# A change to a kernel

A Trainium2 kernel in Tile. Each change is traced through the code before it is run; then its result is given, and at the end why.

## The inputs

From the reference program:

~~~python
D_MODEL = 1024
BATCH = 1
SEQ = 512
DEPTH = 2
CHUNK = 64
QBLOCK = 128
N_A = DEPTH // 2
N_B = DEPTH - N_A
FOX_HEADS = 16
FOX_HEAD_DIM = 64
FOX_WIDTH = FOX_HEADS * FOX_HEAD_DIM
MLA_HEADS = 16
MLA_NOPE = 128
MLA_ROPE = 64
MLA_V = 128
KV_LORA = 256
Q_LORA = 768
ROPE_THETA = 10000.0
D_FF = 2816
CONV_W = 3
EPS = 1e-6
kernel_name = 'hybrid_fox_mla_yoco_convffn'
_drawn_inputs = setup_inputs
def setup_inputs(seed: int = 0) -> dict:
    key = jax.random.key(seed)
    ks = jax.random.split(key, 24)
    f32 = jnp.float32
    res = (2.0 * DEPTH) ** -0.5
    def nrm(k, shape, scale):
        return jax.random.normal(k, shape, f32) * scale
    def gain(k, shape):
        return 1.0 + 0.02 * jax.random.normal(k, shape, f32)
    w_fox_in = jnp.concatenate([
        nrm(ks[2], (N_A, D_MODEL, 3 * FOX_WIDTH), D_MODEL ** -0.5),
        nrm(ks[3], (N_A, D_MODEL, FOX_HEADS), 0.1 * D_MODEL ** -0.5)], axis=-1)
    return {
        'x': jax.random.normal(ks[0], (BATCH, SEQ, D_MODEL), f32),
        'fox_norm': gain(ks[1], (N_A, D_MODEL)),
        'w_fox_in': w_fox_in,
        'b_fox_f': jax.random.uniform(ks[4], (N_A, FOX_HEADS), f32, 1.0, 6.0),
        'w_fox_out': nrm(ks[5], (N_A, FOX_WIDTH, D_MODEL), FOX_WIDTH ** -0.5 * res),
        'kv_in_norm': gain(ks[6], (D_MODEL,)),
        'w_dkv': nrm(ks[7], (D_MODEL, KV_LORA + MLA_ROPE), D_MODEL ** -0.5),
        'kv_norm': gain(ks[8], (KV_LORA,)),
        'w_uk': nrm(ks[9], (KV_LORA, MLA_HEADS * MLA_NOPE), KV_LORA ** -0.5),
        'w_uv': nrm(ks[10], (KV_LORA, MLA_HEADS * MLA_V), KV_LORA ** -0.5),
        'mla_norm': gain(ks[11], (N_B, D_MODEL)),
        'w_dq': nrm(ks[12], (N_B, D_MODEL, Q_LORA), D_MODEL ** -0.5),
        'q_norm': gain(ks[13], (N_B, Q_LORA)),
        'w_uq': nrm(ks[14], (N_B, Q_LORA, MLA_HEADS * (MLA_NOPE + MLA_ROPE)), Q_LORA ** -0.5),
        'w_mla_out': nrm(ks[15], (N_B, MLA_HEADS * MLA_V, D_MODEL), (MLA_HEADS * MLA_V) ** -0.5 * res),
        'ffn_norm': gain(ks[16], (DEPTH, D_MODEL)),
        'w_ffn_in': nrm(ks[17], (DEPTH, D_MODEL, 2 * D_FF), D_MODEL ** -0.5),
        'ffn_conv_w': nrm(ks[18], (DEPTH, CONV_W, 2 * D_FF), CONV_W ** -0.5),
        'ffn_conv_b': nrm(ks[19], (DEPTH, 2 * D_FF), 0.01),
        'w_ffn_out': nrm(ks[20], (DEPTH, D_FF, D_MODEL), D_FF ** -0.5 * res),
        'final_norm': gain(ks[21], (D_MODEL,)),
    }
def setup_inputs(seed=0):
    import zlib
    import numpy as np
    out = dict(_drawn_inputs(seed))
    spreads = {}
    factors = {'fox_norm': 8.0,
     'kv_in_norm': 8.0,
     'kv_norm': 8.0,
     'mla_norm': 8.0,
     'q_norm': 8.0,
     'ffn_norm': 4.981,
     'ffn_conv_b': 8.0,
     'final_norm': 2.744}
    for name, (base, spread) in spreads.items():
        noise = np.random.default_rng([zlib.crc32(name.encode()), seed]).standard_normal(out[name].shape)
        drawn = base * np.exp(spread * noise) if base else spread * noise
        out[name] = __import__('jax').numpy.asarray(drawn.astype(out[name].dtype))
    for name, factor in factors.items():
        out[name] = (out[name] * factor).astype(out[name].dtype)
    return out
~~~

## The kernel

This version passes the check below.

~~~python
from contextlib import ExitStack
import concourse.bass as bass
import concourse.tile as tile
from concourse import mybir
from concourse._compat import with_exitstack
F32 = mybir.dt.float32
F32R = mybir.dt.float32r
AF = mybir.ActivationFunctionType
ALU = mybir.AluOpType
AX = mybir.AxisListType
PSUM = bass.MemoryType.PSUM
DRAM = bass.MemoryType.DRAM
P = 128
S = 512
NT = S // P
D = 1024
KD = D // P
DEPTH = 2
FH, FD = 16, 64
MH, MN, MR, MV = 16, 128, 64, 128
KVL, QL = 256, 768
KQ = QL // P
KL = KVL // P
DFF = 2816
KF = DFF // P
EPS = 1e-6
NEG = -1e38
BIG = 3e38
FSCALE = FD ** -0.5
MSCALE = (MN + MR) ** -0.5
G_FOX, G_FFN, G_KVIN, G_MLA, G_KV, G_Q, G_FIN, G_N = 0, 8, 24, 32, 40, 42, 48, 56
C_ID, C_MF, C_MM, C_COS, C_SIN, C_U, C_N = 0, 128, 640, 1152, 1664, 2176, 2688
VCH = (0, 384, 768, 1040)
FOX_FILL = {12: (4, (0,) * 4), 13: ((0, 0, 1, 1), (1,) * 4), 14: ((0, 1, 2, 2), (2,) * 4), 15: ((2,), (3,) * 7)}
MLA_FILL = {13: ((), ((0, 6),)), 14: (((0, 6),), ((0, 2), (1, 1))), 15: (((0, 1), (1, 2)), ((1, 5),))}
FIN_POOL = (6, 7)
ROPE_POOL = (0,)
@with_exitstack
def tile_kernel(ctx, tc, xT_d, gains_d, bf_d, const_d, conv_d, wv_d, wq_d, wk_d, wfo_d,
                wdq_d, wdkv_d, wuqn_d, wuqr_d, wuk_d, wuv_d, wmo_d, wfi_d, wfu_d, out_d):
    nc = tc.nc
    v, a, g, pe = nc.vector, nc.scalar, nc.gpsimd, nc.tensor
    cp = ctx.enter_context(tc.tile_pool(name="cp", bufs=1))
    wp = ctx.enter_context(tc.tile_pool(name="wp", bufs=2))
    bp = ctx.enter_context(tc.tile_pool(name="bp", bufs=3))
    ps = ctx.enter_context(tc.tile_pool(name="ps", bufs=3, space=PSUM))
    dp = ctx.enter_context(tc.tile_pool(name="dp", bufs=1, space=DRAM))
    cnt = [0]
    def T(pool, shape, dt, tag, bufs=None):
        cnt[0] += 1
        kw = {} if bufs is None else {"bufs": bufs}
        return pool.tile(shape, dt, tag=tag, name=f"{tag}_{cnt[0]}", **kw)
    def acc():
        return T(ps, [P, 512], F32, "acc", 3)
    def att():
        return T(ps, [P, 512], F32, "att", 5)
    def r2():
        return T(cp, [P, 512], F32, "r2", 3)
    def big(k, name):
        return T(bp, [P, 8, 2, S], F32R, "big", 3)[:, :k]
    def f(ap):
        return ap.bitcast(F32)
    def mm3(out, w, x, start, stop):
        (wh, wl), (xh, xl) = w, x
        pe.matmul(out, wh, xh, start=start, stop=False)
        pe.matmul(out, wh, xl, start=False, stop=False)
        pe.matmul(out, wl, xh, start=False, stop=stop)
    def load_w(src, shape, gain=None, eng=None, into=None):
        n = 1
        for s in shape[1:]:
            n *= s
        raw = T(wp, [P, 1024], F32, "raw", 3)[:, :n]
        nc.sync.dma_start(raw, src)
        if gain is not None:
            k, c = gain
            r3 = raw.rearrange("p (k c) -> p k c", c=n // k)
            g.tensor_tensor(out=r3, in0=r3, in1=c.unsqueeze(2).to_broadcast([P, k, n // k]), op=ALU.mult)
        if into is None:
            into = T(wp, [P, 1024], F32R, "whi", 2), T(wp, [P, 1024], F32R, "wlo", 2)
        hi, lo = (t[:, :n] for t in into)
        a.copy(hi, raw)
        (eng or v).tensor_tensor(out=lo, in0=raw, in1=f(hi), op=ALU.subtract)
        names = " ".join(f"d{i}" for i in range(len(shape) - 1))
        kw = {f"d{i}": shape[i + 1] for i in range(len(shape) - 1)}
        pat = f"p ({names}) -> p {names}"
        return hi.rearrange(pat, **kw), lo.rearrange(pat, **kw)
    gains = cp.tile([P, G_N], F32, name="gains")
    nc.scalar.dma_start(gains, gains_d)
    def gain(base, k):
        return gains[:, base + k:base + k + 1]
    xT = cp.tile([P, KD, S], F32, name="xT")
    idf = cp.tile([P, P], F32, name="idf")
    nc.gpsimd.dma_start(idf, const_d[:, C_ID:C_ID + P])
    bfb = cp.tile([P, FH], F32, name="bfb")
    nc.gpsimd.dma_start(bfb, bf_d)
    ones = cp.tile([P, P], F32, name="ones")
    v.memset(ones, 1.0)
    ones_r = cp.tile([P, P], F32R, name="ones_r")
    v.tensor_copy(ones_r, ones)
    mhalf = cp.tile([P, NT], F32, name="mhalf")
    v.memset(mhalf, -0.5)
    warm = cp.tile([P, 2], F32, name="warm")
    a.activation(warm, ones[:, 0:2], AF.Ln)
    class Squares:
        def __init__(self):
            self.sum = None
        def add(self, x_ap, eng):
            sq = r2()
            if eng is a:
                a.activation(sq, x_ap, AF.Square)
            else:
                eng.tensor_tensor(out=sq, in0=x_ap, in1=x_ap, op=ALU.mult)
            if self.sum is None:
                self.sum = sq
            else:
                g.tensor_tensor(out=self.sum, in0=self.sum, in1=sq, op=ALU.add)
    def rstd_of(parts_, n, tiles=range(NT), pt=None):
        pt = att() if pt is None else pt
        m = len(tiles)
        for j, t_ in enumerate(parts_):
            for c, i in enumerate(tiles):
                pe.matmul(pt[:, 2 * c:2 * c + 2], t_[:, i * P:(i + 1) * P], ones[:, 0:2], start=(j + c == 0),
                          stop=(j == len(parts_) - 1 and c == m - 1))
        r = T(cp, [P, NT], F32, "rstd", 3)[:, :m]
        v.tensor_scalar(out=r, in0=pt[:, 0:2 * m].rearrange("p (t two) -> p t two", two=2)[:, :, 0],
                        scalar1=1.0 / n, scalar2=EPS, op0=ALU.mult, op1=ALU.add)
        g.tensor_tensor(out=r, in0=r, in1=mhalf[:, :m], op=ALU.pow)
        return r
    def bcast_ps(r, m=NT):
        rh = T(cp, [P, NT], F32R, "rh", 2)[:, :m]
        rl = T(cp, [P, NT], F32, "rl", 2)[:, :m]
        v.tensor_copy(rh, r)
        v.tensor_tensor(out=rl, in0=r, in1=f(rh), op=ALU.subtract)
        pt = att()[:, :m * P]
        for j, part in enumerate((f(rh), rl)):
            d = T(cp, [P, 512], F32R, "r2", 3)[:, :m * P]
            for i in range(m):
                v.tensor_scalar(out=d[:, i * P:(i + 1) * P], in0=idf, scalar1=part[:, i:i + 1], scalar2=None, op0=ALU.mult)
            pe.matmul(pt, ones_r, d, start=(j == 0), stop=(j == 1))
        return pt
    def bcast(r, R=None):
        pt = bcast_ps(r)
        if R is None:
            R = T(cp, [P, S], F32, "R", 1)
        a.copy(R, pt)
        return R
    def split_x(dst, k, src, gn):
        if gn is None:
            a.copy(dst[:, k, 0, :], src)
            v.tensor_tensor(out=dst[:, k, 1, :], in0=src, in1=f(dst[:, k, 0, :]), op=ALU.subtract)
        else:
            a.activation(dst[:, k, 0, :], src, AF.Copy, scale=gn)
            v.scalar_tensor_tensor(out=dst[:, k, 1, :], in0=src, scalar=gn, in1=f(dst[:, k, 0, :]),
                                   op0=ALU.mult, op1=ALU.subtract)
    def parts(t, k, sl=slice(None)):
        return t[:, k, 0, sl], t[:, k, 1, sl]
    def attn_scores(p_pool, passes, mask):
        nm = T(p_pool, [P, NT], F32, "nm", 2)
        l = T(p_pool, [P, NT], F32, "l", 2)
        es = []
        for i in range(NT):
            n = (i + 1) * P
            s_ps = att()
            mms = passes(i, n)
            for j, (lt, rt) in enumerate(mms):
                pe.matmul(s_ps[:, :n], lt, rt, start=(j == 0), stop=(j == len(mms) - 1))
            e = T(p_pool, [P, n], F32, f"e{i}", 2)
            v.tensor_tensor_reduce(out=e, in0=s_ps[:, :n], in1=mask[:, S - n:], scale=-1.0, scalar=BIG,
                                   op0=ALU.add, op1=ALU.min, accum_out=nm[:, i:i + 1])
            a.activation(e, e, AF.Exp, scale=-1.0, bias=nm[:, i:i + 1], accum_out=l[:, i:i + 1])
            es.append(e)
        rl = T(p_pool, [P, NT], F32, "rl", 2)
        v.reciprocal(rl, l)
        for i in range(NT):
            v.tensor_scalar(out=es[i], in0=es[i], scalar1=rl[:, i:i + 1], scalar2=None, op0=ALU.mult)
        return es
    def attn_pT(p_pool, es):
        out = []
        for j in range(NT):
            w = S - j * P
            pt = att()
            for i in range(j, NT):
                pe.transpose(out=pt[:, (i - j) * P:(i - j + 1) * P], in_=es[i][:, j * P:(j + 1) * P], identity=idf)
            hi = T(p_pool, [P, w], F32R, f"pth{j}", 1)
            lo = T(p_pool, [P, w], F32R, f"ptl{j}", 1)
            a.copy(hi, pt[:, :w])
            v.tensor_tensor(out=lo, in0=pt[:, :w], in1=f(hi), op=ALU.subtract)
            out.append((hi, lo))
        return out
    def out_tile(pt, loads, nk, src):
        k = 0
        for load, kn in loads:
            wh, wl = load()
            for kk in range(kn):
                mm3(pt, (wh[:, kk, :], wl[:, kk, :]), src(k), k == 0, k == nk - 1)
                k += 1
                yield
    def out_proj(tile_of, gbase):
        xs = big(KD, "xs")
        squares = Squares()
        for d in range(KD):
            pt, steps = tile_of(d)
            for _ in steps:
                pass
            v.tensor_tensor(out=xT[:, d, :], in0=pt, in1=xT[:, d, :], op=ALU.add)
            split_x(xs, d, xT[:, d, :], None if gbase is None else gain(gbase, d))
            squares.add(xT[:, d, :], a if d == KD - 1 else g)
        return xs, squares
    class Rstd:
        def __init__(self, squares):
            self.squares, self.step, self.R, self.todo = squares, 0, None, []
        def after(self, evacuate):
            if self.R is None:
                self.todo.append(evacuate)
                if self.step == 0:
                    self.r = rstd_of([self.squares.sum], D)
                else:
                    self.R = bcast(self.r)
                    for e in self.todo:
                        e(self.R)
                self.step += 1
            else:
                evacuate(self.R)
    def ffn(layer, xs, squares, gbase):
        with tc.tile_pool(name=f"ffn{layer}", bufs=1, reuse_waits="tile") as fp:
            conv = T(fp, [P, KF, 2, 4], F32, "conv", 1)
            nc.gpsimd.dma_start(conv, conv_d[layer])
            act = [big(8, "act0"), big(8, "act1"), T(fp, [P, KF - 16, 2, S], F32R, "act2", 1)]
            rstd = Rstd(squares)
            cs = {}
            def evacuate(j, b, pt, R):
                u = T(fp, [P, S], F32, "u", 3)
                v.tensor_tensor(out=u, in0=pt, in1=R, op=ALU.mult)
                cw = conv[:, j, b, :]
                c = cs[b] = T(fp, [P, S], F32, f"c{b}", 2)
                a.activation(c, u, AF.Identity, scale=cw[:, 2:3], bias=cw[:, 3:4])
                for s in (1, 2):
                    v.scalar_tensor_tensor(out=c[:, s:], in0=u[:, :S - s], scalar=cw[:, 2 - s:3 - s],
                                           in1=c[:, s:], op0=ALU.mult, op1=ALU.add)
                if b == 1:
                    sg = T(fp, [P, S], F32, "sg", 2)
                    a.activation(sg, cs[0], AF.Silu)
                    v.tensor_tensor(out=sg, in0=sg, in1=cs[1], op=ALU.mult)
                    split_x(act[j // 8], j % 8, sg, None)
            for j in range(KF):
                for b in range(2):
                    wh, wl = load_w(wfi_d[layer, j, b], [P, KD, P])
                    pt = acc()
                    for k in range(KD):
                        mm3(pt, (wh[:, k, :], wl[:, k, :]), parts(xs, k), k == 0, k == KD - 1)
                    rstd.after(lambda R, j=j, b=b, pt=pt: evacuate(j, b, pt, R))
            chunks = ((0, 8), (8, 8), (16, 6))
            def load(d, c):
                k0, kn = chunks[c]
                return load_w(wfu_d[layer, d, :, k0 * P:(k0 + kn) * P], [P, kn, P])
            def src(k):
                return parts(act[k // 8], k % 8)
            def tile_of(d):
                pt = acc()
                return pt, out_tile(pt, [(lambda c=c: load(d, c), chunks[c][1]) for c in range(3)], KF, src)
            if layer < DEPTH - 1:
                return out_proj(tile_of, gbase)
            squares = Squares()
            for d in range(KD - 1):
                pt, steps = tile_of(d)
                for _ in steps:
                    pass
                v.tensor_tensor(out=xT[:, d, :], in0=pt, in1=xT[:, d, :], op=ALU.add)
                squares.add(xT[:, d, :], g)
            d, H = KD - 1, S // 2
            pts = [acc()[:, :H] for _ in range(2)]
            tail = r2()
            def half(c, w, h, k0=0, k1=8):
                for kk in range(k0, min(k1, chunks[c][1])):
                    k = chunks[c][0] + kk
                    xh, xl = src(k)
                    sl = slice(h * H, (h + 1) * H)
                    mm3(pts[h], (w[0][:, kk, :], w[1][:, kk, :]), (xh[:, sl], xl[:, sl]), k == 0, k == KF - 1)
            def add(h):
                sl = slice(h * H, (h + 1) * H)
                v.tensor_tensor(out=xT[:, d, sl], in0=pts[h], in1=xT[:, d, sl], op=ALU.add)
                a.activation(tail[:, sl], xT[:, d, sl], AF.Square)
            def factors(h):
                return rstd_of([squares.sum, tail], D, tiles=range(h * NT // 2, (h + 1) * NT // 2))
            def spread(r):
                R = bcast_ps(r, NT // 2)
                Rs = r2()[:, :H]
                a.copy(Rs, R)
                return R, Rs
            def finish(h, R, Rs):
                sl = slice(h * H, (h + 1) * H)
                for i in range(0, KD, 2):
                    o = T(fp, [P, 2, H], F32, "o", 6)
                    for e in range(2):
                        if i + e in FIN_POOL:
                            g.tensor_tensor(out=o[:, e, :], in0=xT[:, i + e, sl], in1=Rs, op=ALU.mult)
                            a.activation(o[:, e, :], o[:, e, :], AF.Copy, scale=gain(G_FIN, i + e))
                        else:
                            v.scalar_tensor_tensor(out=o[:, e, :], in0=xT[:, i + e, sl], scalar=gain(G_FIN, i + e),
                                                   in1=R, op0=ALU.mult, op1=ALU.mult)
                    nc.sync.dma_start(out_d[i:i + 2, :, sl].rearrange("d p t -> p d t"), o)
            w = load(d, 0)
            half(0, w, 0)
            half(0, w, 1)
            ws = [load(d, c) for c in (1, 2)]
            half(1, ws[0], 0)
            half(2, ws[1], 0)
            add(0)
            half(1, ws[0], 1, 0, 4)
            r = factors(0)
            half(1, ws[0], 1, 4, 8)
            half(2, ws[1], 1, 0, 1)
            R = spread(r)
            half(2, ws[1], 1, 1, 6)
            add(1)
            r = factors(1)
            finish(0, *R)
            finish(1, *spread(r))
    with tc.tile_pool(name="fx", bufs=1, reuse_waits="tile") as fp:
        mask = T(fp, [P, S], F32, "mask", 1)
        xraw = big(KD, "xraw")
        V = T(bp, [P, NT, FH, 2 * FD], F32R, "big", 3)
        squares = Squares()
        def load_v(c, kp):
            if c == 2:
                nc.sync.dma_start(xT[:, 2 * kp, :], xT_d[2 * kp])
            w = load_w(wv_d[c][kp], [P, 2, VCH[c + 1] - VCH[c]])
            if c == 2:
                nc.sync.dma_start(xT[:, 2 * kp + 1, :], xT_d[2 * kp + 1])
            return w
        def mm_v(c, kp, w, pts):
            n = VCH[c + 1] - VCH[c]
            for kk in range(2):
                k = 2 * kp + kk
                if c == 2:
                    split_x(xraw, k, xT[:, k, :], gain(G_FOX, k))
                    squares.add(xT[:, k, :], v if k % 2 else a)
                for t in range(NT):
                    xh, xl = parts(xraw, k, slice(t * P, (t + 1) * P))
                    o = pts[t][:, :n]
                    pe.matmul(o, xh, w[0][:, kk, :], start=(k == 0), stop=False)
                    pe.matmul(o, xh, w[1][:, kk, :], start=False, stop=False)
                    pe.matmul(o, xl, w[0][:, kk, :], start=False, stop=(k == KD - 1))
        def split_v(c, pts, rs):
            h0, h1 = VCH[c] // FD, min(VCH[c + 1], D) // FD
            for t in range(NT):
                vs = pts[t][:, :(h1 - h0) * FD].rearrange("p (h d) -> p h d", d=FD)
                vh = V[:, t, h0:h1, 0:FD]
                a.activation(vh, vs, AF.Copy, scale=rs[:, t:t + 1])
                v.scalar_tensor_tensor(out=V[:, t, h0:h1, FD:2 * FD], in0=vs, scalar=rs[:, t:t + 1], in1=f(vh),
                                       op0=ALU.mult, op1=ALU.subtract)
        def forget(pts, rs):
            z = T(fp, [P, NT, FH], F32, "z", 1)
            zn = T(fp, [P, NT, FH], F32, "zn", 1)
            for t in range(NT):
                v.scalar_tensor_tensor(out=z[:, t, :], in0=pts[t][:, D - VCH[2]:VCH[3] - VCH[2]],
                                       scalar=rs[:, t:t + 1], in1=bfb, op0=ALU.mult, op1=ALU.add)
            v.tensor_scalar(out=zn, in0=z, scalar1=-1.0, scalar2=None, op0=ALU.mult)
            v.tensor_tensor(out=zn, in0=z, in1=zn, op=ALU.max)
            a.activation(zn, zn, AF.Exp, scale=-1.0)
            a.activation(zn, zn, AF.Ln, bias=1.0)
            v.tensor_scalar(out=z, in0=z, scalar1=0.0, scalar2=None, op0=ALU.min)
            v.tensor_tensor(out=z, in0=z, in1=zn, op=ALU.subtract)
            return z
        cum_d = dp.tile([2, FH, 4, S], F32R, name="cum_d")
        def cumulate(z):
            cps = att()
            for t in range(NT):
                pe.matmul(cps[0:FH, t * P:S], z[:, t, :], U[:, 0:S - t * P], start=(t == 0), stop=(t == NT - 1))
            chi = T(fp, [P, S], F32R, "ptl0", 1)[0:FH]
            clo = T(fp, [P, S], F32R, "m1", 2)[0:FH]
            a.copy(chi, cps[0:FH, :])
            v.tensor_tensor(out=clo, in0=cps[0:FH, :], in1=f(chi), op=ALU.subtract)
            for r, src in ((0, chi), (1, clo)):
                nc.gpsimd.dma_start(cum_d[0, :, r, :], src)
                neg = T(fp, [P, S], F32R, "m2", 2)[0:FH]
                v.tensor_scalar(out=neg, in0=f(src), scalar1=-1.0, scalar2=None, op0=ALU.mult)
                nc.gpsimd.dma_start(cum_d[1, :, 2 + r, :], neg)
        def normalise(ks):
            for k in ks:
                t_ = r2()
                v.tensor_tensor(out=t_, in0=xT[:, k, :], in1=R, op=ALU.mult)
                split_x(xn, k, t_, gain(G_FOX, k))
        steps = [(c, kp) for c in (2, 0, 1) for kp in range(KD // 2)]
        w = load_v(*steps[0])
        U = T(fp, [P, S], F32, "e3", 2)
        nc.gpsimd.dma_start(U, const_d[:, C_U:C_U + S])
        nc.gpsimd.dma_start(mask, const_d[:, C_MF:C_MF + S])
        cst = T(fp, [P, S], F32R, "pth0", 1)[0:FH]
        v.memset(cst.bitcast(F32), 1.0)
        for r in (2, 3):
            nc.gpsimd.dma_start(cum_d[0, :, r, :], cst)
            nc.gpsimd.dma_start(cum_d[1, :, r - 2, :], cst)
        for i, (c, kp) in enumerate(steps):
            if kp == 0:
                pts = [acc() if t < (1 if c == 0 else 2) else att() for t in range(NT)]
            w_next = load_v(*steps[i + 1]) if i + 1 < len(steps) else None
            mm_v(c, kp, w, pts)
            w = w_next
            if (c, kp) == (2, 3):
                pts2 = pts
            elif (c, kp) == (0, 0):
                rs = rstd_of([squares.sum], D, pt=pts2[3][:, 504:512])
                split_v(2, pts2, rs)
                z = forget(pts2, rs)
            elif (c, kp) == (0, 1):
                R = bcast(rs)
                xn = big(KD, "xn")
            elif (c, kp) == (0, 2):
                cumulate(z)
            elif (c, kp) == (0, 3):
                split_v(0, pts, rs)
            elif c == 1:
                normalise((2 * kp, 2 * kp + 1))
        split_v(1, pts, rs)
        oT = big(KD, "oT")
        qs, ks = {}, {}
        def proj_q(j):
            wh, wl = load_w(wq_d[j], [P, KD, P], eng=g)
            pt = acc()
            for k in range(KD):
                mm3(pt, (wh[:, k, :], wl[:, k, :]), parts(xn, k), k == 0, k == KD - 1)
                if k < KD - 1:
                    yield
            for e in range(2):
                t1 = T(fp, [P, S], F32R, "t1", 4)
                t2 = T(fp, [P, S], F32R, "t2", 4)
                nc.gpsimd.dma_start(t2[64:68], cum_d[0, 2 * j + e])
                src = pt[64 * e:64 * e + 64, :]
                a.activation(t1[0:64], src, AF.Copy, scale=FSCALE)
                v.scalar_tensor_tensor(out=t1[64:128], in0=src, scalar=FSCALE, in1=f(t1[0:64]),
                                       op0=ALU.mult, op1=ALU.subtract)
                a.copy(t2[0:64], f(t1[0:64]))
                qs[2 * j + e] = t1, t2
            yield
        def proj_k(j):
            wh, wl = load_w(wk_d[j], [P, KD, P], eng=g)
            pt = acc()
            for k in range(KD):
                mm3(pt, (wh[:, k, :], wl[:, k, :]), parts(xn, k), k == 0, k == KD - 1)
                if k < KD - 1:
                    yield
            for e in range(2):
                m1 = T(fp, [P, S], F32R, "m1", 2)
                m2 = T(fp, [P, S], F32R, "m2", 2)
                nc.gpsimd.dma_start(m2[64:68], cum_d[1, 2 * j + e])
                src = pt[64 * e:64 * e + 64, :]
                a.copy(m1[0:64], src)
                v.tensor_tensor(out=m2[0:64], in0=src, in1=f(m1[0:64]), op=ALU.subtract)
                a.copy(m1[64:128], f(m1[0:64]))
                ks[2 * j + e] = m1, m2
            yield
        def scores(h):
            (t1, t2), (m1, m2) = qs.pop(h), ks.pop(h)
            def passes(i, n):
                sl = slice(i * P, (i + 1) * P)
                return [(t1[:, sl], m1[:, :n]), (t2[0:68, sl], m2[0:68, :n])]
            return attn_scores(fp, passes, mask)
        def values(h, pT, op_t):
            e = h % 2
            po = acc()
            for i in range(2):
                for j in range(NT):
                    pe.matmul(po[:, j * P:S], V[:, j, h, :], pT[j][i], start=(i + j == 0), stop=(i == 1 and j == NT - 1))
            tmp = r2()
            a.copy(tmp[0:64], po[64:128, :])
            v.tensor_tensor(out=op_t[64 * e:64 * e + 64, :], in0=po[0:64, :], in1=tmp[0:64], op=ALU.add)
        def wo_tile(d, pt, early):
            def load(c):
                tags = (("m1", 2), ("m2", 2)) if d == 4 else (("t1", 4), ("t2", 4))
                into = [T(fp, [P, S], F32R, t, n) for t, n in tags]
                return load_w(wfo_d[d, :, c * S:(c + 1) * S], [P, KD // 2, P], eng=g, into=into)
            loads = [(lambda c=c: load(c), KD // 2) for c in (0, 1)] if early else [(lambda: load_w(wfo_d[d], [P, KD, P]), KD)]
            return pt, out_tile(pt, loads, KD, lambda k: parts(oT, k))
        def fillers():
            for j in range(1, FH // 2):
                yield from proj_q(j)
                yield from proj_k(j)
        for u in (proj_q(0), proj_k(0)):
            for _ in u:
                pass
        es = {0: scores(0)}
        stream, ahead = fillers(), {}
        def fill(what):
            if isinstance(what, int):
                for _ in range(what):
                    next(stream)
            else:
                for d in what:
                    if d not in ahead:
                        ahead[d] = wo_tile(d, acc() if d < 2 else att(), d >= 2)
                    next(ahead[d][1])
        fill(12)
        for h in range(FH):
            if h + 1 < FH:
                es[h + 1] = scores(h + 1)
            fill(FOX_FILL.get(h, (4, 4))[0])
            pT = attn_pT(fp, es.pop(h))
            fill(FOX_FILL.get(h, (4, 4))[1])
            if h % 2 == 0:
                op_t = r2()
            values(h, pT, op_t)
            if h % 2:
                split_x(oT, h // 2, op_t, None)
        fill((4,) * 7)
        xs, squares = out_proj(lambda d: ahead[d] if d in ahead else wo_tile(d, acc(), False), G_FFN)
    xs, squares = ffn(0, xs, squares, None)
    with tc.tile_pool(name="ml", bufs=1, reuse_waits="tile") as mp:
        cosT = T(mp, [P, S], F32, "cosT", 1)
        sinT = T(mp, [P, S], F32, "sinT", 1)
        nc.gpsimd.dma_start(cosT, const_d[:, C_COS:C_COS + S])
        nc.gpsimd.dma_start(sinT, const_d[:, C_SIN:C_SIN + S])
        qc = T(bp, [P, KQ + KL, S], F32, "big", 3)
        rstd = Rstd(squares)
        def down(w_d, gbase, dst):
            wh, wl = load_w(w_d, [P, KD, P], gain=(KD, gains[:, gbase:gbase + KD]))
            pt = acc()
            for k in range(KD):
                mm3(pt, (wh[:, k, :], wl[:, k, :]), parts(xs, k), k == 0, k == KD - 1)
            rstd.after(lambda R: v.tensor_tensor(out=dst, in0=pt, in1=R, op=ALU.mult))
        def latents(base, nk, Rl, gbase):
            for k in range(nk):
                t_ = r2()
                v.tensor_tensor(out=t_, in0=qc[:, base + k, :], in1=Rl, op=ALU.mult)
                split_x(lat, base + k, t_, gain(gbase, k))
        def rope(A):
            c, t_ = r2(), r2()
            g.tensor_tensor(out=c, in0=A, in1=cosT, op=ALU.mult)
            for i in range(4):
                o, x = slice(32 * i, 32 * i + 32), slice(32 * (i ^ 1), 32 * (i ^ 1) + 32)
                (g if i in ROPE_POOL else v).tensor_tensor(out=t_[o], in0=A[x], in1=sinT[x], op=ALU.mult)
            v.tensor_tensor(out=A, in0=c, in1=t_, op=ALU.add)
        def split_ps(dst, pt, sc):
            a.activation(dst[:, 0, :], pt, AF.Copy, scale=sc)
            v.scalar_tensor_tensor(out=dst[:, 1, :], in0=pt, scalar=sc, in1=f(dst[:, 0, :]),
                                   op0=ALU.mult, op1=ALU.subtract)
        rot, tns, kns, Vs = {}, {}, {}, {}
        def mm_lat(w, k0, n):
            pt = acc()
            for k in range(n):
                mm3(pt, (w[0][:, k, :], w[1][:, k, :]), parts(lat, k0 + k), k == 0, k == n - 1)
            return pt
        def mm_rope(j):
            return mm_lat(load_w(wuqr_d[j], [P, KQ, P], eng=g), 0, KQ)
        def turn(pt):
            A = r2()
            a.activation(A, pt, AF.Copy, scale=MSCALE)
            rope(A)
            return A
        def split_rot(j, A):
            tr = T(mp, [P, 2, S], F32R, "tr", 1)
            for e in range(2):
                sl, ot = slice(64 * e, 64 * e + 64), slice(64 - 64 * e, 128 - 64 * e)
                a.copy(tr[sl, e, :], A[sl])
                v.tensor_tensor(out=tr[ot, e, :], in0=A[sl], in1=f(tr[sl, e, :]), op=ALU.subtract)
            rot[j] = tr
        def proj_q(h):
            pt = mm_lat(load_w(wuqn_d[h], [P, KQ, P], eng=g), 0, KQ)
            tns[h] = T(mp, [P, 2, S], F32R, "tn", 2)
            split_ps(tns[h], pt, MSCALE)
        def proj_k(h):
            pt = mm_lat(load_w(wuk_d[h], [P, KL, P], eng=g), KQ, KL)
            kns[h] = T(mp, [P, 2, S], F32R, "kn", 2)
            split_ps(kns[h], pt, 1.0)
        def proj_v(j):
            wh, wl = load_w(wuv_d[j], [P, KL, 2 * MV], eng=g)
            Vp = T(mp, [P, NT, 2, 2 * MV], F32R, "Vp", 1)
            for t in range(NT):
                o = acc()[:, :2 * MV]
                for k in range(KL):
                    xh, xl = parts(lat, KQ + k, slice(t * P, (t + 1) * P))
                    pe.matmul(o, xh, wh[:, k, :], start=(k == 0), stop=False)
                    pe.matmul(o, xh, wl[:, k, :], start=False, stop=False)
                    pe.matmul(o, xl, wh[:, k, :], start=False, stop=(k == KL - 1))
                a.copy(Vp[:, t, 0, :], o)
                v.tensor_tensor(out=Vp[:, t, 1, :], in0=o, in1=f(Vp[:, t, 0, :]), op=ALU.subtract)
            Vs[j] = Vp
        def mscores(h):
            tr, tn, kn, e = rot[h // 2], tns.pop(h), kns.pop(h), h % 2
            def passes(i, n):
                sl = slice(i * P, (i + 1) * P)
                return [(tn[:, 0, sl], kn[:, 0, :n]), (tn[:, 0, sl], kn[:, 1, :n]), (tn[:, 1, sl], kn[:, 0, :n]),
                        (tr[:, e, sl], mr[:, 0, :n]), (tr[:, e, sl], mr[:, 1, :n])]
            return attn_scores(mp, passes, mask)
        def mvalues(h, pT):
            e, Vp = h % 2, Vs[h // 2]
            po = acc()
            for i, c in ((0, 0), (0, 1), (1, 0)):
                for j in range(NT):
                    pe.matmul(po[:, j * P:S], Vp[:, j, c, e * MV:(e + 1) * MV], pT[j][i], start=(i + j + c == 0),
                              stop=(i == 1 and j == NT - 1))
            split_ps(oTs[h // 8][:, h % 8], po, 1.0)
        squares = Squares()
        for j in range(KQ):
            down(wdq_d[j], G_MLA, qc[:, j, :])
            if j:
                for i in ((0, 1) if j == 1 else (j,)):
                    squares.add(qc[:, i, :], a if i == KQ - 1 else g)
        lat = big(KQ + KL, "lat")
        down(wdkv_d[0], G_KVIN, qc[:, KQ, :])
        r = rstd_of([squares.sum], QL)
        down(wdkv_d[1], G_KVIN, qc[:, KQ + 1, :])
        latents(0, KQ, bcast(r, T(mp, [P, S], F32, "e3", 2)), G_Q)
        krt = r2()
        down(wdkv_d[KL], G_KVIN, krt)
        mask = T(cp, [P, S], F32, "R", 1)
        nc.gpsimd.dma_start(mask, const_d[:, C_MM:C_MM + S])
        squares = Squares()
        for k in range(KL):
            squares.add(qc[:, KQ + k, :], a if k else v)
        pt = mm_rope(0)
        proj_q(0)
        r = rstd_of([squares.sum], KVL)
        rope(krt)
        mr = T(mp, [P, 2, S], F32R, "mr", 1)
        a.copy(mr[:, 0, :], krt)
        v.tensor_tensor(out=mr[:, 1, :], in0=krt, in1=f(mr[:, 0, :]), op=ALU.subtract)
        proj_q(1)
        latents(KQ, KL, bcast(r, T(mp, [P, S], F32, "e3", 2)), G_KV)
        split_rot(0, turn(pt))
        proj_k(0)
        oTs = [big(8, "oT0"), big(8, "oT1")]
        def mo_tile(d, pt):
            return pt, out_tile(pt, [(lambda c=c: load_w(wmo_d[d, :, c * D:(c + 1) * D], [P, 8, P]), 8) for c in (0, 1)],
                                MH, lambda k: parts(oTs[k // 8], k % 8))
        ahead = {}
        def fill(d, n):
            if d not in ahead:
                ahead[d] = mo_tile(d, acc() if d == 0 else att())
            for _ in range(n):
                next(ahead[d][1])
        es = {0: mscores(0)}
        proj_k(1)
        proj_k(2)
        proj_q(2)
        for h in range(MH):
            more = h + 2 < MH
            if h + 1 < MH:
                es[h + 1] = mscores(h + 1)
            if h % 2 == 0:
                if more:
                    pt = mm_rope(h // 2 + 1)
                proj_v(h // 2)
                if more:
                    A = turn(pt)
            elif more:
                proj_q(h + 2)
            fill_mla = MLA_FILL.get(h, ((), ()))
            for d, n in fill_mla[0]:
                fill(d, n)
            pT = attn_pT(mp, es.pop(h))
            if more and h % 2 == 0:
                split_rot(h // 2 + 1, A)
            if h + 3 < MH:
                proj_k(h + 3)
                if h % 2:
                    proj_q(h + 3)
            for d, n in fill_mla[1]:
                fill(d, n)
            mvalues(h, pT)
        xs, squares = out_proj(lambda d: ahead[d] if d in ahead else mo_tile(d, acc()), G_FFN + KD)
    ffn(1, xs, squares, None)
def _constants():
    import numpy as np
    c = np.zeros((P, C_N), np.float32)
    i, j = np.arange(P)[:, None], np.arange(P)[None, :]
    c[:, C_ID:C_ID + P] = i == j
    c[:, C_MF + S - P:C_MF + S] = np.where(j <= i, 0.0, NEG)
    c[:, C_MM + S - 64:C_MM + S] = np.where(i < 64, NEG, 0.0)
    pos = np.arange(S, dtype=np.float32)
    inv = (np.float32(10000.0) ** (-np.arange(0, MR, 2, dtype=np.float32) / np.float32(MR))).astype(np.float32)
    ang = (inv[:, None] * pos[None, :]).astype(np.float32)
    cos, sin = np.cos(ang.astype(np.float64)), np.sin(ang.astype(np.float64))
    c[:, C_COS:C_COS + S] = np.concatenate([cos] * 4)
    c[:, C_SIN:C_SIN + S] = np.concatenate([sin, -sin] * 2)
    c[:, C_U:C_U + S] = i <= np.arange(S)[None, :]
    return c
def _layout(a):
    import numpy as np
    a = {k: np.asarray(x) for k, x in a.items()}
    def cols(w, c0, n):
        k = w.shape[0] // P
        return np.ascontiguousarray(w[:, c0:c0 + n].reshape(k, P, n).transpose(1, 0, 2)).reshape(P, k * n)
    def tiles(w, n=P):
        return np.stack([cols(w, c, n) for c in range(0, w.shape[1], n)])
    def vec(x):
        return x.reshape(-1, P).T
    o = {}
    o["xT"] = np.ascontiguousarray(a["x"][0].T).reshape(KD, P, S)
    o["gains"] = np.concatenate([vec(a["fox_norm"][0]), vec(a["ffn_norm"]), vec(a["kv_in_norm"]), vec(a["mla_norm"][0]),
                                 vec(a["kv_norm"]), vec(a["q_norm"][0]), vec(a["final_norm"])], axis=1)
    o["bf"] = np.broadcast_to(a["b_fox_f"], (P, FH))
    o["const"] = _constants()
    cw = np.concatenate([a["ffn_conv_w"], a["ffn_conv_b"][:, None]], axis=1)
    o["conv"] = cw.reshape(DEPTH, 4, 2, KF, P).transpose(0, 4, 3, 2, 1)
    w = a["w_fox_in"][0]
    wv = w[:, 2 * D:]
    for c in range(3):
        n = VCH[c + 1] - VCH[c]
        o[f"wv{c}"] = np.stack([cols(wv[2 * P * k:2 * P * (k + 1)], VCH[c], n) for k in range(KD // 2)])
    o["wq"] = tiles(w[:, :D])
    o["wk"] = tiles(w[:, D:2 * D])
    o["wfo"] = tiles(a["w_fox_out"][0])
    o["wdq"] = tiles(a["w_dq"][0])
    wd = a["w_dkv"]
    o["wdkv"] = tiles(np.concatenate([wd, wd[:, KVL:]], axis=1))
    uq = a["w_uq"][0].reshape(QL, MH, MN + MR)
    o["wuqn"] = tiles(uq[:, :, :MN].reshape(QL, MH * MN))
    o["wuqr"] = tiles(uq[:, :, MN:].reshape(QL, MH * MR))
    o["wuk"] = tiles(a["w_uk"])
    o["wuv"] = tiles(a["w_uv"], 2 * MV)
    o["wmo"] = tiles(a["w_mla_out"][0])
    o["wfi"] = np.stack([np.stack([tiles(x[:, :DFF]), tiles(x[:, DFF:])], axis=1) for x in a["w_ffn_in"]])
    o["wfu"] = np.stack([tiles(x) for x in a["w_ffn_out"]])
    return {k: np.ascontiguousarray(x, dtype=np.float32) for k, x in o.items()}
_ORDER = ["xT", "gains", "bf", "const", "conv", "wv", "wq", "wk", "wfo", "wdq", "wdkv", "wuqn", "wuqr", "wuk", "wuv", "wmo",
          "wfi", "wfu"]
def kernel(**inputs):
    import numpy as np
    import concourse.bacc as bacc
    from concourse.bass_utils import run_bass_kernel_spmd
    arrays = _layout(inputs)
    nc = bacc.Bacc("TRN2", target_bir_lowering=False, num_devices=1)
    aps = {}
    for name, x in arrays.items():
        aps[name] = nc.dram_tensor(f"in_{name}", x.shape, F32, kind="ExternalInput").ap()
    aps["wv"] = [aps[f"wv{c}"] for c in range(3)]
    out = nc.dram_tensor("out_xT", (KD, P, S), F32, kind="ExternalOutput").ap()
    with tile.TileContext(nc) as tc:
        tile_kernel(tc, *[aps[n] for n in _ORDER], out)
    r = run_bass_kernel_spmd(nc, [{f"in_{n}": x for n, x in arrays.items()}], core_ids=[0])
    got = r.results[0]["out_xT"]
    return np.ascontiguousarray(got.reshape(D, S).T)[None]
~~~

## The check

Each version is built for the chip and then run in the instruction-level simulator with its race detector on. The run must end, and the outputs must be finite and agree with the reference within bounds. A version can fail by a data race, a semaphore race, a deadlock, NaN or inf, wrong values, a read of memory that it has not written, or a refusal by the build. The simulator fills memory that was never written with NaN and refuses most reads of bytes that still belong to an earlier tile. Tile gives a tile its slot at its first write; tiles of one tag take their slots in the order in which the code first writes them, while other ready work may be reordered; a deadlock over slots is found when the kernel is built.

## Change 1, to the kernel above

~~~diff
--- before.py
+++ after.py
@@ -30,6 +30,7 @@
 MSCALE = (MN + MR) ** -0.5
 G_FOX, G_FFN, G_KVIN, G_MLA, G_KV, G_Q, G_FIN, G_N = 0, 8, 24, 32, 40, 42, 48, 56
 C_ID, C_MF, C_MM, C_COS, C_SIN, C_U, C_N = 0, 128, 640, 1152, 1664, 2176, 2688
+R2 = 3
 VCH = (0, 384, 768, 1040)
 FOX_FILL = {12: (4, (0,) * 4), 13: ((0, 0, 1, 1), (1,) * 4), 14: ((0, 1, 2, 2), (2,) * 4), 15: ((2,), (3,) * 7)}
 MLA_FILL = {13: ((), ((0, 6),)), 14: (((0, 6),), ((0, 2), (1, 1))), 15: (((0, 1), (1, 2)), ((1, 5),))}
@@ -55,7 +56,7 @@
     def att():
         return T(ps, [P, 512], F32, "att", 5)
     def r2():
-        return T(cp, [P, 512], F32, "r2", 3)
+        return T(cp, [P, 512], F32, "r2", R2)
     def big(k, name):
         return T(bp, [P, 8, 2, S], F32R, "big", 3)[:, :k]
     def f(ap):
@@ -104,7 +105,7 @@
     class Squares:
         def __init__(self):
             self.sum = None
-        def add(self, x_ap, eng):
+        def add(self, x_ap, eng, adder=None):
             sq = r2()
             if eng is a:
                 a.activation(sq, x_ap, AF.Square)
@@ -113,7 +114,7 @@
             if self.sum is None:
                 self.sum = sq
             else:
-                g.tensor_tensor(out=self.sum, in0=self.sum, in1=sq, op=ALU.add)
+                (adder or g).tensor_tensor(out=self.sum, in0=self.sum, in1=sq, op=ALU.add)
     def rstd_of(parts_, n, tiles=range(NT), pt=None):
         pt = att() if pt is None else pt
         m = len(tiles)
@@ -133,7 +134,7 @@
         v.tensor_tensor(out=rl, in0=r, in1=f(rh), op=ALU.subtract)
         pt = att()[:, :m * P]
         for j, part in enumerate((f(rh), rl)):
-            d = T(cp, [P, 512], F32R, "r2", 3)[:, :m * P]
+            d = T(cp, [P, 512], F32R, "r2", R2)[:, :m * P]
             for i in range(m):
                 v.tensor_scalar(out=d[:, i * P:(i + 1) * P], in0=idf, scalar1=part[:, i:i + 1], scalar2=None, op0=ALU.mult)
             pe.matmul(pt, ones_r, d, start=(j == 0), stop=(j == 1))
@@ -600,24 +601,25 @@
         down(wdkv_d[0], G_KVIN, qc[:, KQ, :])
         r = rstd_of([squares.sum], QL)
         down(wdkv_d[1], G_KVIN, qc[:, KQ + 1, :])
-        latents(0, KQ, bcast(r, T(mp, [P, S], F32, "e3", 2)), G_Q)
+        Rq = bcast(r, T(mp, [P, S], F32, "e3", 2))
+        squares = Squares()
+        for k in range(KL):
+            squares.add(qc[:, KQ + k, :], a, v)
+        latents(0, KQ, Rq, G_Q)
         krt = r2()
         down(wdkv_d[KL], G_KVIN, krt)
+        r = rstd_of([squares.sum], KVL)
         mask = T(cp, [P, S], F32, "R", 1)
         nc.gpsimd.dma_start(mask, const_d[:, C_MM:C_MM + S])
-        squares = Squares()
-        for k in range(KL):
-            squares.add(qc[:, KQ + k, :], a if k else v)
         pt = mm_rope(0)
+        latents(KQ, KL, bcast(r, T(mp, [P, S], F32, "e3", 2)), G_KV)
         proj_q(0)
-        r = rstd_of([squares.sum], KVL)
+        split_rot(0, turn(pt))
+        proj_q(1)
         rope(krt)
         mr = T(mp, [P, 2, S], F32R, "mr", 1)
         a.copy(mr[:, 0, :], krt)
         v.tensor_tensor(out=mr[:, 1, :], in0=krt, in1=f(mr[:, 0, :]), op=ALU.subtract)
-        proj_q(1)
-        latents(KQ, KL, bcast(r, T(mp, [P, S], F32, "e3", 2)), G_KV)
-        split_rot(0, turn(pt))
         proj_k(0)
         oTs = [big(8, "oT0"), big(8, "oT1")]
         def mo_tile(d, pt):
~~~

### Trace

1. Hunks in the diff's order.
 - `R2 = 3` is a new module constant.
 - `r2()` takes `R2` as its buffer count: tag "r2", pool `cp`, [128, 512] F32.
 - `Squares.add` gains `adder=None`, and the sum goes to `(adder or g)`.
 - `bcast_ps` takes its diagonal tile `d` from tag "r2" with `R2`.
 - The MLA prologue is reordered. The key/value squares move before `latents(0, KQ, ...)` with both squares on ScalarE and the sum on VectorE. `rstd_of([squares.sum], KVL)` moves up to follow `down(wdkv_d[KL], ...)`. `latents(KQ, KL, ...)` moves between `mm_rope(0)` and `proj_q(0)`. `split_rot(0, turn(pt))` moves before `proj_q(1)`, and `rope(krt)` with the `mr` split now follows `proj_q(1)`.
 - Tags touched: "r2", "e3", "rstd", "rh", "rl", "acc", "att", "tn", "raw", "whi", "wlo", "tr", "mr", "big", "R".

2. `R2`. The value is 3, the literal that stood in both places. Both users of the tag pass the same name, so the count does not differ between them, and space does not change. Three slots remain the bound for every order below.

3. `adder`. Existing callers pass two arguments, so `(adder or g)` gives GpSimd as before. The new caller passes `(a, v)`: `a.activation(sq, x_ap, AF.Square)` reads `qc` in SBUF and writes SBUF, then VectorE adds two SBUF tiles that both start at partition 0. The Trainium skill's Vector page ties its hang to inputs in different quadrants, and here they start in the same one. The operands are legal.

4. Are `qc[:, 6, :]` and `qc[:, 7, :]` written before the moved squares? `rstd.after` is called by `down`. For j = 0 it makes `self.r`; for j = 1 it makes `self.R` and flushes the two queued evacuations. From j = 2 on it evacuates at once. `down(wdkv_d[0])` and `down(wdkv_d[1])` therefore write `qc` 6 and 7 in code order before `squares.add(qc[:, KQ + k, :], a, v)`. The reads follow the writes.

5. The name `r`. `r = rstd_of([squares.sum], QL)` is consumed by `Rq = bcast(r, ...)` before `squares` is rebound, and the second `r = rstd_of([squares.sum], KVL)` comes before `bcast(r, ...)` for `G_KV`. No value crosses over. "rstd" has 3 slots for three results (`rstd.r`, the QL one and the KVL one). The two "e3" tiles fit 2 slots.

6. Other tags. `mm_rope(0)` leaves `pt` in one of 3 "acc" slots until `turn(pt)`; `proj_q(0)` takes another and frees it after `split_ps`. "tn" takes two tiles for heads 0 and 1, with 2 slots. `lat` parts 0 to 5 are written by the first `latents` before `mm_rope(0)` reads them, and parts 6 and 7 before `proj_k(0)`. `mask` in tag "R" comes after `down(wdkv_d[KL])`, the last reader of `rstd.R`, exactly where it stood relative to that reader. None of these blocks.

7. Now "r2" by hand, three slots X, Y, Z, in first-write order.
 - q squares: the sum is held and each `sq` is transient; `rstd_of(..., QL)` ends the sum.
 - `bcast` for q: two `d` tiles, each freed by its matmul.
 - kv squares: sum in X, second `sq` in Y, freed after the VectorE add.
 - `latents(0, KQ)`: six `t_` tiles alternate over Y and Z while X holds the sum. Each is freed by its `split_x`.
 - `krt`: first written by the evacuation `v.tensor_tensor(out=dst, in0=pt, in1=R, ...)`, say in Y.
 - `rstd_of([squares.sum], KVL)`: reads X, then X is free.
 - `bcast` for kv: two `d` tiles in X and Z, both freed by matmuls.
 - `latents(KQ, KL)`: two `t_` tiles in X and Z, both freed.
 All of this fits with at most three live.

8. Next comes `split_rot(0, turn(pt))`. Is `krt` still live? Its readers are `rope(krt)`, `a.copy(mr[:, 0, :], krt)` and the subtraction into `mr[:, 1, :]`, all printed after `proj_q(1)`. So Y stays with `krt`. `turn` does `A = r2()` and writes it by `a.activation(A, pt, AF.Copy, scale=MSCALE)`: X. Then `rope(A)` does `c, t_ = r2(), r2()`. `g.tensor_tensor(out=c, in0=A, in1=cosT, ...)` writes `c`: Z. The first of four pieces, `tensor_tensor(out=t_[o], in0=A[x], ...)`, is the first write of `t_`, a fourth live tile with three slots.

9. Can any of the three be released before `t_` is written?
 - `c` is last read by `v.tensor_tensor(out=A, in0=c, in1=t_, op=ALU.add)`, which needs `t_`.
 - `A` is read by the same four pieces, rewritten by that same add, and read again in `split_rot`, so it also waits for `t_`.
 - `krt` waits for `rope(krt)`, which allocates its own `c` and `t_` in "r2". Those are first written after the `t_` of `rope(A)` in the code's order, and tiles of one tag are first written in that order.
 So `t_` waits for a slot whose holders all wait for `t_`: a closed cycle.

10. Could reordering of ready work undo it? Hoisting `rope(krt)` ahead would put its `c` and `t_` before the tiles of `rope(A)` in the tag, which the order of first writes excludes. Giving `krt` a later slot is excluded as well: its only first write is in `down`, ahead of `A`. In the old order `rope(krt)` and the `mr` split came before `turn(pt)`, so `krt`, `c`, `t_` made three, then `A`, `c`, `t_` made three. The move makes four.

11. Remaining places. In the head loop `turn(pt)` runs after `krt` is finished, with only `A`, `c`, `t_` live. `tr` is one slot: `split_rot(1, A)` comes after `mscores(1)`, the last user of `rot[0]`. These sites are unchanged and add no fault.

12. Weighing. The reordered squares, names and operands hold. The slot cycle on "r2" depends on no timing: `krt`, `A` and `c` occupy all three slots, and `t_` can never be placed. It would be met during scheduling while building, before any value is computed. The forecast is a deadlock over slots.

Verdict before the run: it deadlocks (chance of passing: 3 in 100).

### Result

The version deadlocked.

~~~text
DeadlockException: Deadlock detected!
Tile r2_1152_5845 (needed by I-5848, InstTensorTensor from kernel.py::532) is waiting for a slot of tag 'r2' of pool 'cp' (bufs=3); all of that tag's slots are held by r2_1125_5718, r2_1150_5842, r2_1151_5844.
Tile att_1199_6029 (needed by I-6030, InstMatmult from kernel.py::167) is waiting for a slot of tag 'att' of pool 'ps' (bufs=5); all of that tag's slots are held by att_1171_5916, att_1173_5925, att_1175_5934, att_1177_5943, att_1197_6020.
Tile kn_1238_6188 (needed by I-6189, InstActivation from kernel.py::535) is waiting for a slot of tag 'kn' of pool 'ml' (bufs=2); all of that tag's slots are held by kn_1184_5971, kn_1189_5987.
Tile whi_1274_6326 (needed by I-6328, InstTensorCopy from kernel.py::82) is waiting for a slot of tag 'whi' of pool 'wp' (bufs=2); all of that tag's slots are held by whi_1252_6252, whi_1269_6310.
Tile raw_1318_6524 (needed by I-6525, InstDMACopy from kernel.py::74) is waiting for a slot of tag 'raw' of pool 'wp' (bufs=3); all of that tag's slots are held by raw_1273_6324, raw_1290_6411, raw_1294_6436.
If the tiles on a line above must be live at the same time, raise bufs= for their tag or give some of them another tag.
  line 731, in kernel: with tile.TileContext(nc) as tc:
~~~

## Trying a fix

Steps 8 and 9 found this: r2_1152_5845 is `t_` in `turn`; the holders r2_1125_5718, r2_1150_5842 and r2_1151_5844 are `krt`, `A` and `c`. The att, kn, whi and raw lines likely follow from it. The repair must finish `krt` before `turn(pt)`.

~~~diff
--- before.py
+++ after.py
@@ -615,10 +615,10 @@
         latents(KQ, KL, bcast(r, T(mp, [P, S], F32, "e3", 2)), G_KV)
         proj_q(0)
-        split_rot(0, turn(pt))
-        proj_q(1)
         rope(krt)
         mr = T(mp, [P, 2, S], F32R, "mr", 1)
         a.copy(mr[:, 0, :], krt)
         v.tensor_tensor(out=mr[:, 1, :], in0=krt, in1=f(mr[:, 0, :]), op=ALU.subtract)
+        split_rot(0, turn(pt))
+        proj_q(1)
         proj_k(0)
         oTs = [big(8, "oT0"), big(8, "oT1")]
~~~

`rope(krt)` now holds `krt`, `c` and `t_`, three tiles in three slots, and the `mr` split ends `krt`. Then `A`, `c` and `t_` are again three. The early squares, both early `latents` and `R2` stay as changed, and no space is added. `pt` keeps its acc slot slightly longer, but only `proj_q(0)` takes another in between. A second hidden fault in the moved `latents` remains a small risk. Chance of passing: 94 in 100.

The patched version passed the check.

The run confirms that the build and the check pass with the `krt` lines ahead of `turn(pt)`; the patched version was not run on a chip. The patch cures the slot cycle and gives up only the late place of `rope(krt)` and the `mr` split. "The repair must finish `krt` before `turn(pt)`" is too strict: a tag of its own for `krt` would also break the cycle, though its slot needs 2,048 more bytes a partition, for which space would have to be freed elsewhere. "Both early `latents`" counts one too many: only `latents(KQ, KL, ...)` was moved earlier, while `latents(0, KQ, ...)` keeps its place and now follows the moved squares.

## Why change 1 failed

The rule that decides the case comes from the check's statement: tiles of one tag are first written in code order, and a deadlock over slots is found when the kernel is built. A tile whose last reader stands behind a later request in its own tag can therefore hold the slot which that request needs. Before the change, `rope(krt)` and the `mr` split stood ahead of `turn(pt)`, so no more than three tiles were live.

On a chip. The build stops while the instructions are being ordered, so no program exists and nothing reaches a chip.

The trace in hindsight. The forecast of a deadlock was right. Steps 8 and 9 decided it and hold: the message repeats their set tile for tile. The result also bears out step 10, since no reordering let `t_` in, and step 12 placed the stop at build time, where it came. The patched version keeps the early squares, the moved `latents(KQ, KL, ...)` and `turn(pt)` ahead of `proj_q(1)`, and it passes, which agrees with steps 3 to 6 on operands, names and other tags. The passing run showed no second fault.

To carry over. When a change moves a tile's last reader past code that allocates from the same tag, recount the live tiles of that tag at the new place, including those taken inside helpers such as `rope`, and compare the count with `bufs`.
